# A change to a kernel

A Trainium2 kernel in raw Bass. Each change is traced through the code before it is run; then its result is given, and at the end why.

## The inputs

From the reference program:

~~~python
D_MODEL = 1024
BATCH = 1
SEQ = 1024
DEPTH = 1
CHUNK = 64
PLE_DIM = 256
NORM_EPS = 1e-6
NEG_INF = -1e30
GLA_HEADS = 4
GLA_DK = 128
GLA_DV = 256
GLA_GATE_RANK = 16
GLA_GATE_TEMP = 16.0
SWA_Q_HEADS = 16
SWA_KV_HEADS = 4
SWA_GROUP = SWA_Q_HEADS // SWA_KV_HEADS
SWA_HEAD_DIM = 64
SWA_WINDOW = 128
SWA_WINDOW_CHUNKS = SWA_WINDOW // CHUNK
PEER_HEADS = 8
PEER_NKEYS = 128
PEER_EXPERTS = PEER_NKEYS * PEER_NKEYS
PEER_QDIM = 256
PEER_HALF = PEER_QDIM // 2
PEER_TOPK = 16
PEER_TOKEN_BLOCK = 128
IN_SIZES = (GLA_HEADS * GLA_DK, GLA_HEADS * GLA_DK, GLA_HEADS * GLA_DV, GLA_HEADS * GLA_DV, GLA_GATE_RANK,
            SWA_Q_HEADS * SWA_HEAD_DIM, SWA_KV_HEADS * SWA_HEAD_DIM, SWA_KV_HEADS * SWA_HEAD_DIM)
IN_OFFSETS = tuple(sum(IN_SIZES[:i + 1]) for i in range(len(IN_SIZES) - 1))
IN_WIDTH = sum(IN_SIZES)
kernel_name = 'hybrid_gla_swa_peer_block'
_drawn_inputs = setup_inputs
def setup_inputs(seed: int = 0) -> dict:
    key = jax.random.key(seed)
    ks = jax.random.split(key, 24)
    f32 = jnp.float32
    L = DEPTH
    D = D_MODEL
    def nrm(k, shape, scale):
        return jax.random.normal(k, shape, f32) * scale
    def gain(k, shape):
        return 1.0 + 0.02 * jax.random.normal(k, shape, f32)
    return {
        'x': nrm(ks[0], (BATCH, SEQ, D), 1.0),
        'p': nrm(ks[1], (DEPTH, BATCH, SEQ, PLE_DIM), 1.0),
        'norm_mix': gain(ks[2], (L, D)),
        'w_in': nrm(ks[3], (L, D, IN_WIDTH), D ** -0.5),
        'w_gla_a2': nrm(ks[4], (L, GLA_GATE_RANK, GLA_HEADS * GLA_DK), GLA_GATE_RANK ** -0.5),
        'b_gla_a': 1.0 + nrm(ks[5], (L, GLA_HEADS * GLA_DK), 0.1),
        'gla_onorm': gain(ks[6], (L, GLA_DV)),
        'swa_sinks': nrm(ks[7], (L, SWA_Q_HEADS), 0.5),
        'w_gla_out': nrm(ks[8], (L, GLA_HEADS * GLA_DV, D), (GLA_HEADS * GLA_DV) ** -0.5),
        'w_swa_out': nrm(ks[9], (L, SWA_Q_HEADS * SWA_HEAD_DIM, D), (SWA_Q_HEADS * SWA_HEAD_DIM) ** -0.5),
        'w_branch_gate': nrm(ks[10], (L, D, 2 * D), D ** -0.5),
        'b_branch_gate': nrm(ks[11], (L, 2 * D), 0.02),
        'w_out': nrm(ks[12], (L, D, D), D ** -0.5),
        'norm_ffn': gain(ks[13], (L, D)),
        'peer_wq': nrm(ks[14], (L, D, PEER_HEADS * PEER_QDIM), D ** -0.5),
        'peer_subkeys': nrm(ks[15], (L, 2, PEER_NKEYS, PEER_HALF), PEER_HALF ** -0.5),
        'peer_u': nrm(ks[16], (L, PEER_EXPERTS, D), D ** -0.5),
        'peer_v': nrm(ks[17], (L, PEER_EXPERTS, D), 0.2),
        'norm_ple': gain(ks[18], (L, D)),
        'w_ple_gate': nrm(ks[19], (L, D, D), D ** -0.5),
        'w_ple_proj': nrm(ks[20], (L, PLE_DIM, D), PLE_DIM ** -0.5),
        'norm_final': gain(ks[21], (D,)),
    }
def setup_inputs(seed=0):
    import zlib
    import numpy as np
    out = dict(_drawn_inputs(seed))
    spreads = {}
    factors = {'norm_mix': 3.431,
     'b_gla_a': 2.963,
     'gla_onorm': 16.121,
     'swa_sinks': 64.0,
     'b_branch_gate': 8.0,
     'norm_ffn': 34.016,
     'norm_ple': 64.0,
     'norm_final': 7.544}
    for name, (base, spread) in spreads.items():
        noise = np.random.default_rng([zlib.crc32(name.encode()), seed]).standard_normal(out[name].shape)
        drawn = base * np.exp(spread * noise) if base else spread * noise
        out[name] = __import__('jax').numpy.asarray(drawn.astype(out[name].dtype))
    for name, factor in factors.items():
        out[name] = (out[name] * factor).astype(out[name].dtype)
    return out
~~~

## The kernel

This version passes the check below. Parts that the changes do not touch are left out, as marked.

~~~python
from contextlib import ExitStack
import numpy as np
import concourse.bass as bass
from concourse import mybir
ALU = mybir.AluOpType
ACT = mybir.ActivationFunctionType
AX = mybir.AxisListType
F32 = mybir.dt.float32
U32 = mybir.dt.uint32
P = 128
D = 1024
KT = D // P
SEQ = 1024
NTILE = SEQ // P
CHUNK = 64
EPS = 1e-6
GH, GDK, GDV, GRANK, GTEMP = 4, 128, 256, 16, 16.0
QH, KVH, HD = 16, 4, 64
GROUP = QH // KVH
BAND = 3 * CHUNK
FAR = 1e33
NH, NK, TOPK = 8, 128, 16
NHEAD = NTILE * NH
LOW = -3.0e38
SEGS = (1, 2, 2, 2, 1)
NSEG = len(SEGS)
TT = max(SEGS)
SEG = TT * P
AT = [sum(SEGS[:s]) for s in range(NSEG)]
PW = 256
RS = 3
DS = 3
TK = 11
NS = 10
HB = 2
STEPS = TOPK // 2
ROWS = NHEAD * TOPK
END = NHEAD * STEPS
PER_TILE = NH * STEPS
AHEAD = 2 * STEPS
ODD = tuple(range(1, TOPK, 2))
ON_PE = [(), ODD, ODD, ODD, ODD, ODD, ODD, ODD]
SPARE = 6
IS_PE = [at % TOPK in ON_PE[at // (NH * TOPK)] and at % (NH * TOPK) >= SPARE for at in range(ROWS)]
PE_UPTO, DVE_UPTO = [0], [0]
for _at in range(ROWS):
    PE_UPTO.append(PE_UPTO[-1] + IS_PE[_at])
    DVE_UPTO.append(DVE_UPTO[-1] + (not IS_PE[_at]))
GROUPS = ((0, 1), (2, 3), (4, 5), (6,), (7,))
HOST = {0: 2, 1: 3, 2: 4}
GUEST = {h: q for q, h in HOST.items()}
TAIL = ["T0", "T1", "pg0", "pg1", "pg2", "pg3", "pp", "T2"]
TILES_BY = [sum(len(g) for g in GROUPS[:q]) for q in range(len(GROUPS) + 1)]
def tiles_in(s, n):
    return len(GROUPS[s]) if n in TAIL else SEGS[s]
def front_names(s):
    tt = SEGS[s]
    names = ["nx", "hT0", "hT1", "ga", "gk0", "gk1", "la", "gv0", "gv1", "gv2", "gv3", "gq0", "gq1", "u0",
             "gr0", "gr1", "gr2", "gr3", "o0", "sk", "sv", "t0"]
    names += {1: ["sq0", "sq1", "lg0", "sq2", "ex0", "sq3", "va0", "bgg0", "lg1", "bgg1", "ex1", "glo0", "va1", "bgg2",
                  "glo1", "bgg3", "glo2", "bgs0", "glo3"],
              2: ["sq0", "o1", "sq1", "sq2", "t1", "sq3", "lg0", "bgg0", "ex0", "bgg1", "va0", "glo0", "lg1", "bgg2",
                  "ex1", "glo1", "va1", "bgg3", "lg2", "glo2", "ex2", "bgs0", "va2", "lg3", "glo3", "ex3", "bgs1",
                  "va3"],
              3: ["sq0", "o1", "sq1", "t1", "o2", "sq2", "t2", "lg0", "sq3", "ex0", "bgg0", "va0", "lg1", "bgg1",
                  "ex1", "glo0", "va1", "lg2", "bgg2", "ex2", "glo1", "va2", "lg3", "bgg3", "ex3", "glo2", "va3",
                  "lg4", "bgs0", "ex4", "va4", "lg5", "glo3", "ex5", "bgs1", "va5"]}[tt]
    names += (["bgs1"] if tt == 1 else []) + ["swo0", "bgs2", "swo1", "bgs3", "swo2", "swo3",
                                                     "wo0", "wo1", "wo2", "wo3", "rt", "hb0", "hb1", "wq0", "wq1"]
    if s in GUEST:
        names += ["T0", "wq2", "T1", "wq3", "pg0", "wq4", "pg1", "wq5", "pg2", "wq6", "pg3", "wq7", "pp", "wq8", "T2"]
    else:
        names += [f"wq{j}" for j in range(2, NH + 1)]
    return names
PIECES = ([f"{w}{c}" for w, n in (("gk", 2), ("gv", 4), ("gq", 2), ("gr", 4)) for c in range(n)] + ["sk", "sv"]
          + [f"{w}{c}" for w, n in (("sq", 4), ("bgg", 4), ("glo", 4), ("bgs", 4), ("swo", 4), ("wo", 4), ("wq", NH),
                                    ("pg", 4)) for c in range(n)] + ["pp"])
BEHIND = {"hT0": "nx", "la": "ga", "u0": "la", "o0": "u0", "t0": "o0", "o1": "t0", "t1": "o1", "o2": "t1", "t2": "o2",
          "T1": "T0", "T2": "pp", "wo0": "swo3", "rt": "wo3", "hb0": "rt", "bgg2": "glo0", "bgg3": "glo1",
          "bgs0": "glo2", "bgs1": "glo3", "bgs2": "swo0", "bgs3": "swo1", "swo2": "swo0", "swo3": "swo1",
          "glo2": "glo0", "glo3": "glo1"}
BEHIND.update({f"ex{b}": f"lg{b}" for b in range(2 * TT)})
BEHIND.update({f"va{b}": f"ex{b}" for b in range(2 * TT)})
BEHIND.update({f"lg{b + 1}": f"va{b}" for b in range(2 * TT - 1)})
def plan():
    found = []
    for s in range(NSEG):
        names = [(GUEST[s] if n in TAIL else s, n) for n in front_names(s)]
        last = [n for _, n in names].index("wq1")
        due = PER_TILE * AT[s] - AHEAD - 2
        begin = found[-1][0] + 1 if found else due - last
        at = {}
        for i, (of, n) in enumerate(names):
            step = begin + i * (due - begin) // last if i <= last else due + i - last
            step = max([step, *list(at.values())[-1:], at.get(BEHIND.get(n), step - 1) + 1])
            at[n] = step
            found.append((step, of, n))
    for q, tiles in enumerate(GROUPS):
        if q not in HOST:
            begin = max(found[-1][0] + 1, PER_TILE * (tiles[-1] + 1) + 4)
            found += [(begin + i, q, n) for i, n in enumerate(TAIL)]
    return found
PLAN = plan()
FIRST, LAST = PLAN[0][0], PLAN[-1][0] + 1
STEP_OF = {(s, n): at for at, s, n in PLAN}
AT_STEP = {}
for _at, _s, _n in PLAN:
    AT_STEP.setdefault(_at, []).append((_s, _n))
def feature_banks(tt):
    return [(0, 1)] if 2 * tt * P <= 512 else [(0,), (1,)]
def token_banks(tt):
    return [tuple(range(t, min(t + 2, tt))) for t in range(0, tt, 2)]
def bank_uses(s, n):
    tt = tiles_in(s, n)
    fb, tb = len(feature_banks(tt)), len(token_banks(tt))
    if n in ("hT0", "hT1", "hb0", "hb1"):
        return 2 * fb
    if n in ("t0", "t1", "t2"):
        return 2
    if n in ("ga", "la"):
# ... lines 121 to 129 left out
    if n in PIECES:
        return tb if n[:2] in ("gk", "gv", "gr", "wo", "pg") or n == "sv" else fb
    return 0
USES_END, _n = {}, 0
# ... lines 134 to 136 left out
def has_vector_part(s, n):
    if n[:2] == "wq":
        return n != "wq0"
    return n in ("nx", "ga", "la", "u0", "o0", "o1", "o2", "T0", "pp", "T2", "wo3", "rt") or (
        n in ("t0", "t1") and int(n[1]) + 1 < SEGS[s]) or n[:2] in ("lg", "ex") or n[:3] in ("glo", "swo")
VEC_ORDER, _n = {}, 0
for _, _s, _name in PLAN:
# ... lines 144 to 146 left out
LOADS = [((s, n), n, USES_END[s, n] - (len(token_banks(SEGS[s])) if n[:2] == "wq" and n != "wq0" else 0))
         for _, s, n in PLAN if n in PIECES]
BATCHES = [sum(2 * t for t in SEGS[:s]) for s in range(NSEG + 1)]
def seg_of(i):
    return max(s for s in range(NSEG) if AT[s] <= i)
class Count:
    def __init__(self):
        self.n = 0
    def next(self):
        self.n += 1
        return self.n
def build(nc, a, out):
    with ExitStack() as ctx:
        def sb(name, shape, dt=F32):
            return ctx.enter_context(nc.sbuf_tensor(name, shape, dt))
        def ps(name, shape):
            return ctx.enter_context(nc.psum_tensor(name, shape, F32))
        def sem(name):
            return ctx.enter_context(nc.semaphore(name))
        def dram(name, shape):
            return nc.dram_tensor(name, shape, F32, kind="Internal").ap()
# ... lines 168 to 191 left out
        def by_feature_tile(b):
            return b[:].rearrange("p (f n) -> p f n", f=KT)
        def by_token_tile(b):
            return b[:].rearrange("p (t n) -> p t n", t=TT)
# ... lines 196 to 210 left out
        HALF = 512 * TT
        loga = bufE[:, 0:HALF].rearrange("p (t n) -> p t n", t=TT)
        zs = bufE[:, HALF:2 * HALF].rearrange("p (t n) -> p t n", t=TT)
        otok = bufE[:, HALF:HALF + GH * GDV]
        junk_o = bufE[:, HALF + GH * GDV:HALF + GH * GDV + GDV] if TT > 2 else bufX[:, 2048:2048 + GDV]
        gates = bufE[:, 0:HALF].rearrange("p (b f n) -> p b f n", b=2, f=2)
        branch = bufE[:, HALF:2 * HALF].rearrange("p (b f n) -> p b f n", b=2, f=2)
# ... lines 218 to 236 left out
        sm = sb("sm", [P, 5, 2 * GROUP])
        uv = sb("uv", [P, NS, 2 * D])
        hbuf = sb("hbuf", [P, HB, D])
        acc = sb("acc", [P, 2, D])
        diag = sb("diag", [P, DS, P])
# ... lines 242 to 257 left out
        bank = ps("bank", [P, 2, 512])
        wide = ps("wide", [P, 4, 512])
# ... lines 260 to 267 left out
        vec_step = sem("vec_step")
# ... lines 269 to 274 left out
        u_full = sem("u_full")
# ... lines 276 to 280 left out
        gffn_in = sem("gffn_in")
        h_in = [sem(f"h_in{i}") for i in range(HB)]
        acc_in = [sem(f"acc_in{i}") for i in range(2)]
        topk_step = sem("topk_step")
        topk_exp = sem("topk_exp")
        share_step = sem("share_step")
        idx_ready = sem("idx_ready")
        uv_in = [sem(f"uv_in{i}") for i in range(NS)]
        dot_done = sem("dot_done")
        v_used_dve = sem("v_used_dve")
# ... lines 291 to 297 left out
        tp_in = sem("tp_in")
        gfin_in = sem("gfin_in")
        tail_out = sem("tail_out")
        consts = [(ident[:], a["ident"]), (tri[:], a["tri"]), (chunk_of[:], a["chunk_of"]),
                  (dist[:], a["dist"]), (iota16[:], a["iota16"].partition_broadcast(P)),
                  (g_mix[:], a["g_mix"]), (g_ple[:], a["g_ple"]), (g_on[:], a["g_on"]),
                  (b_bg[:], a["b_bg"]), (sinks[:], a["sinks"].partition_broadcast(P)),
                  (wga[:], a["wga"]),
                  (wa2[:], a["wa2"]), (subk[:], a["subk"])]
        CONST_READY = 16 * len(consts)
        SETUP = 5
        x_t = a["x"].rearrange("(t p) d -> p t d", p=P)
        out_t = out.rearrange("(t p) d -> p t d", p=P)
        uw = [wide[:, 2 * b:2 * b + 2, :].rearrange("p b (h n) -> p (b h) n", h=2) for b in range(2)]
        ow = uw[0]
        def vector_done(eng, now, s, n):
            assert STEP_OF[s, n] < STEP_OF[now], (now, s, n)
            eng.wait_ge(vec_done, VEC_ORDER[s, n])
        def last_batch(s):
            return 2 * SEGS[s] - 1
        block = ctx.enter_context(nc.Block())
        @block.sync
        def _(sp):
            def tiles(t, s):
                return t[AT[s]:AT[s] + SEGS[s]].rearrange("t p d -> p t d")
            def x_rows(s):
                return x_t[:, AT[s]:AT[s] + SEGS[s], :]
            loaded = Count()
            def weights_for(n):
                while loaded.n < len(LOADS) and STEP_OF[LOADS[loaded.n][0]] <= n:
                    m = loaded.next() - 1
                    _, name, _ = LOADS[m]
                    if m >= RS:
                        sp.wait_ge(bank_full, LOADS[m - RS][2])
                    sp.dma_start(slab[:, m % RS, :], a["slabs"][PIECES.index(name)]).then_inc(slab_in[m % RS], 16)
            def after_stage(at, s, n):
                if at == 1 and n == "bgs3":
                    sp.wait_ge(bank_full, USES_END[s, "bgs3"])
                    sp.dma_start(x1[:, 0:SEGS[s], :], x_rows(s)).then_inc(xres_in, 16)
                if at == 2 and n == "swo3":
                    sp.wait_ge(vec_done, VEC_ORDER[s, "swo3"])
                    sp.dma_start(g_ffn, a["g_ffn"].partition_broadcast(P)).then_inc(gffn_in, 16)
                if at == 2 and n == "wo3":
                    sp.wait_ge(vec_done, VEC_ORDER[s, "wo3"])
                    sp.dma_start(tiles(x1_d, s), x1[:, 0:SEGS[s], :]).then_inc(x1_out, 16)
                if at == 2 and n == "rt":
                    sp.wait_ge(vec_done, VEC_ORDER[s, "rt"])
                    sp.dma_start(tiles(h_d, s), h2[:, 0:SEGS[s], :]).then_inc(h_out, 16)
                if at == 1 and n == f"wq{NH}" and s + 1 < NSEG:
                    sp.wait_ge(bank_full, USES_END[s, n])
                    sp.dma_start(xs[:, 0:SEGS[s + 1], :], x_rows(s + 1)).then_inc(x_in, 16)
                if at == 0 and n == "T0":
                    tiles_of = GROUPS[s]
                    t0, tt = tiles_of[0], len(tiles_of)
                    if s in HOST:
                        sp.wait_ge(x1_out, 16 * (HOST[s] + 1))
                        sp.wait_ge(vec_done, VEC_ORDER[HOST[s], "rt"])
                    elif s - 1 in HOST:
                        sp.wait_ge(tail_out, 16 * s)
                    else:
                        sp.wait_ge(tail_out, 16 * s)
                    for t in tiles_of:
                        sp.wait_ge(x2_out[t % 2], 16 * (t // 2 + 1))
                    sp.dma_start(x2[:, 0:tt, :], x2_d[t0:t0 + tt].rearrange("t p d -> p t d")).then_inc(x2_in, 16)
                    if s in HOST:
                        sp.wait_ge(bank_full, USES_END[HOST[s], f"va{last_batch(HOST[s])}"])
                    sp.dma_start(tpT[:, :, 0:tt * P], a["pT"][:, :, t0 * P:(t0 + tt) * P]).then_inc(tp_in, 16)
                    sp.dma_start(g_fin, a["g_fin"].partition_broadcast(P)).then_inc(gfin_in, 16)
                if at == 2 and n == "T2":
                    sp.wait_ge(vec_done, VEC_ORDER[s, "T2"])
                    t0, tt = GROUPS[s][0], len(GROUPS[s])
                    sp.dma_start(out_t[:, t0:t0 + tt, :], x2[:, 0:tt, :]).then_inc(tail_out, 16)
            sp.dma_start(xs[:, 0:SEGS[0], :], x_rows(0)).then_inc(x_in, 16)
            for dst, src in consts:
                sp.dma_start(dst, src).then_inc(const_in, 16)
            for n in range(FIRST, LAST + 3):
                i, at = divmod(n + 10, PER_TILE)
                if at == 0 and 0 <= i < NTILE:
                    sp.wait_ge(x1_out, 16 * (seg_of(i) + 1))
                    if i >= 2:
                        sp.wait_ge(x2_out[i % 2], 16 * (i // 2))
                    sp.dma_start(acc[:, i % 2, :], x1_d[i]).then_inc(acc_in[i % 2], 16)
                i, at = divmod(n + (10 if HB > 1 else 0), PER_TILE)
                if at == 0 and 0 <= i < NTILE:
                    sp.wait_ge(h_out, 16 * (seg_of(i) + 1))
                    if i >= HB:
                        sp.wait_ge(dot_done, (i - HB + 1) * NH * TOPK)
                    sp.dma_start(hbuf[:, i % HB, :], h_d[i]).then_inc(h_in[i % HB], 16)
                i, at = divmod(n - 3, PER_TILE)
                if at == 0 and 1 <= i <= NTILE:
                    sp.wait_ge(x2_done, i)
                    sp.dma_start(x2_d[i - 1], acc[:, (i - 1) % 2, :]).then_inc(x2_out[(i - 1) % 2], 16)
                for at in range(3):
                    for s, name in AT_STEP.get(n - at, []):
                        after_stage(at, s, name)
                weights_for(n + 2)
            assert loaded.n == len(LOADS)
            sp.wait_ge(tail_out, 16 * len(GROUPS))
        @block.gpsimd
        def _(pool):
            for at in range(ROWS):
                g, k = divmod(at, TOPK)
                if k == 0:
                    pool.wait_ge(idx_ready, g + 1)
                if at >= NS:
                    if IS_PE[at - NS]:
                        pool.wait_ge(v_used_pe, PE_UPTO[at - NS + 1])
                    else:
                        pool.wait_ge(v_used_dve, DVE_UPTO[at - NS + 1])
                nc.gpsimd.indirect_dma_start(
                    out=uv[:, at % NS, :], out_offset=None, in_=a["uv"],
                    in_offset=bass.IndirectOffsetOnAxis(ap=idx[:, g % 4, k:k + 1], axis=0)
                    ).then_inc(uv_in[at % NS], 16)
        @block.tensor
        def _(pe):
            mm = nc.tensor.matmul
            used = Count()
            pieces = Count()
            def bank_for():
                n = used.next() - 1
                if n >= 2:
                    pe.wait_ge(emptied, n - 1)
                return bank[:, n % 2, :]
            def emptied_through(s, n):
                pe.wait_ge(emptied, USES_END[s, n])
            def next_piece():
                n = pieces.next() - 1
                pe.wait_ge(slab_in[n % RS], 16 * (n // RS + 1))
                return slab[:, n % RS, :].rearrange("p (k n) -> p k n", k=KT)
            def turned(src, f0, tt):
                for f in range(f0, f0 + 4, 2):
                    for gs in feature_banks(tt):
                        b = bank_for()
                        for g in gs:
                            for t in range(tt):
                                c0 = ((g - gs[0]) * tt + t) * P
                                m = nc.tensor.transpose(b[:, c0:c0 + P], src[:, t, (f + g) * P:(f + g) * P + P],
                                                        ident[:])
                        m.then_inc(bank_full, 1)
            def by_feature(src, tt):
                w = next_piece()
                for gs in feature_banks(tt):
                    b = bank_for()
                    for g in gs:
                        if g:
                            add_rows()
                        o = b[:, (g - gs[0]) * tt * P:(g - gs[0] + 1) * tt * P]
                        for k in range(KT):
                            m = mm(o, w[:, k, g * P:g * P + P], src(k), start=(k == 0), stop=(k == KT - 1))
                    m.then_inc(bank_full, 1)
            def by_token(src, tt):
                w = next_piece()
                for ts in token_banks(tt):
                    b = bank_for()
                    for t in ts:
                        if t:
                            add_rows()
                        c0 = (t - ts[0]) * PW
                        for k in range(KT):
                            m = mm(b[:, c0:c0 + PW], src[:, k, t * P:t * P + P], w[:, k, :],
                                   start=(k == 0), stop=(k == KT - 1))
                    m.then_inc(bank_full, 1)
            def features(src, tt):
                return lambda k: src[:, k, 0:tt * P]
            def u_of(t):
                for half in range(2):
                    r0 = half * CHUNK
                    for h in range(GH):
                        m = mm(uw[half][:, h, :], kdec[r0:r0 + CHUNK, t, h * GDK:h * GDK + GDK],
                               gv[r0:r0 + CHUNK, t, h * GDV:h * GDV + GDV], start=True, stop=True)
                    m.then_inc(u_full, 1)
            def o_of(t):
                for half in range(2):
                    r0 = half * CHUNK
                    c0 = t * P + r0
                    for h in range(GH):
                        m = mm(ow[r0:r0 + CHUNK, h, :], gqT[:, h, c0:c0 + CHUNK], state[:, half, h, :],
                               start=True, stop=True)
                m.then_inc(o_full, 1)
            def turn_o():
                for odd in range(2):
                    b = bank_for()
                    for j in range(4):
                        f = 2 * j + odd
                        m = nc.tensor.transpose(b[:, j * P:j * P + P], otok[:, f * P:f * P + P], ident[:])
                    m.then_inc(bank_full, 1)
            def logits(batch):
                t = batch // 2
                for e in range(2):
                    g = 2 * (batch % 2) + e
                    r0 = (g % 2) * HD
                    for j in range(GROUP):
                        o = wide[:, 2 * e + j // 2, (j % 2) * BAND:(j % 2) * BAND + BAND]
                        m = mm(o, sqT[r0:r0 + HD, (g // 2) * GROUP + j, t * P:t * P + P],
                               skT[r0:r0 + HD, g // 2, t * P:t * P + BAND], start=True, stop=True)
                m.then_inc(logit_full, 1)
            def values(batch):
                t = batch // 2
                for e in range(2):
                    g = 2 * (batch % 2) + e
                    r0 = (g % 2) * HD
                    for half in range(2):
                        b = bank_for()
                        for j in range(2):
                            for blk in range(2):
                                c0 = (2 * j + blk) * P
                                m = nc.tensor.transpose(b[:, c0:c0 + P], probs[:, GROUP * e + 2 * half + j,
                                                                              blk * P:blk * P + P], ident[:])
                        m.then_inc(bank_full, 1)
                    pe.wait_ge(emptied, used.n)
                    b = bank_for()
                    for blk in range(2):
                        m = mm(b[r0:r0 + HD, :], sv[:, t + blk, g * HD:g * HD + HD], pT[:, :, blk, :],
                               start=(blk == 0), stop=(blk == 1))
                    m.then_inc(bank_full, 1)
            def stage(s, n):
                tt, now = tiles_in(s, n), (s, n)
                kind, c = (n[:-1], int(n[-1])) if n[-1].isdigit() else (n, 0)
                if n not in PIECES or n in ("glo0", "swo0", "wo0", "wq0", "pg0"):
                    add_rows()
                if kind == "hT":
                    if c == 0:
                        pe.wait_ge(scaled, AT[s] + tt)
                    turned(xs, 4 * c, tt)
                elif n == "ga":
                    emptied_through(s, "hT1")
                    b = bank_for()
                    for k in range(KT):
                        m = mm(b[0:GRANK, 0:tt * P], wga[:, k, :], hT[:, k, 0:tt * P], start=(k == 0), stop=(k == KT - 1))
                    m.then_inc(bank_full, 1)
                    pe.wait_ge(emptied, used.n)
                    for t in range(tt):
                        mm(bank_for(), aT[:, t * P:t * P + P], wa2[:], start=True, stop=True).then_inc(bank_full, 1)
                elif kind in ("gk", "gv", "gr") or n == "sv":
                    by_token(hT, tt)
                elif kind in ("gq", "sq", "bgg", "bgs") or n == "sk":
                    by_feature(features(hT, tt), tt)
                elif n == "la":
                    vector_done(pe, now, s, "ga")
                    b = bank_for()
                    for t in range(tt):
                        for h in range(GH):
                            c0 = (h * tt + t) * 2
                            m = mm(b[:, c0:c0 + 2], loga[:, t, h * GDK:h * GDK + GDK], chunk_of[:],
                                   start=True, stop=True)
                    m.then_inc(bank_full, 1)
                    for t in range(tt):
                        mm(bank_for(), tri[:], loga[:, t, :], start=True, stop=True).then_inc(bank_full, 1)
                elif n == "u0":
                    emptied_through(s, "gv3")
                    vector_done(pe, now, s, "la")
                    u_of(0)
                elif kind == "o":
                    emptied_through(s, "gq1")
                    vector_done(pe, now, s, "t0" if c else "u0")
                    o_of(c)
                elif kind == "t":
                    vector_done(pe, now, s, f"o{c}")
                    turn_o()
                    if c + 1 < tt:
                        u_of(c + 1)
                elif kind == "lg":
                    emptied_through(s, "sq3" if c % 2 else "sq1")
                    if c == 0:
                        vector_done(pe, now, s, f"o{tt - 1}")
                    else:
                        vector_done(pe, now, s, f"lg{c - 1}")
                    logits(c)
                elif kind == "va":
                    vector_done(pe, now, s, f"ex{c}")
                    values(c)
                elif kind == "glo":
                    if c == 0:
                        emptied_through(s, f"t{tt - 1}")
                    by_feature(lambda k: yglT[:, k, 0:tt, :], tt)
                elif kind == "swo":
                    if c == 0:
                        emptied_through(s, f"va{last_batch(s)}")
                    by_feature(features(yswT, tt), tt)
                elif kind == "wo":
                    if c == 0:
                        vector_done(pe, now, s, "swo3")
                    by_token(mT, tt)
                elif kind == "hb":
                    if c == 0:
                        vector_done(pe, now, s, "rt")
                    turned(h2, 4 * c, tt)
                elif kind == "wq":
                    if c == 0:
                        emptied_through(s, "hb1")
                    asked = used.n
                    if c < NH:
                        by_feature(features(h2T, tt), tt)
                    if c:
                        pe.wait_ge(emptied, asked)
                        for ts in token_banks(tt):
                            b = bank_for()
                            for t in ts:
                                for f in range(2):
                                    c0 = (t - ts[0]) * PW + f * P
                                    m = mm(b[:, c0:c0 + P], pq[:, (c - 1) % 2, f, t * P:t * P + P],
                                           subk[:, f, :], start=True, stop=True)
                            m.then_inc(bank_full, 1)
                elif n == "T1":
                    pe.wait_ge(tail_scaled, TILES_BY[s + 1])
                    for f in range(0, KT, 4):
                        turned(tn, f, tt)
                elif kind == "pg":
                    if c == 0:
                        emptied_through(s, "T1")
                    by_token(thT, tt)
                elif n == "pp":
                    w = next_piece().rearrange("p k n -> p (k n)").rearrange("p (k n) -> p k n", k=2)
                    pe.wait_ge(tp_in, 16 * (s + 1))
                    for q in range(2):
                        for t in range(tt):
                            b = bank_for()
                            for k in range(2):
                                m = mm(b, tpT[:, k, t * P:t * P + P], w[:, k, q * 512:q * 512 + 512],
                                       start=(k == 0), stop=(k == 1))
                            m.then_inc(bank_full, 1)
            def add_row(at):
                i = at // (NH * TOPK)
                m = PE_UPTO[at]
                first, last = PE_UPTO[i * NH * TOPK], PE_UPTO[(i + 1) * NH * TOPK] - 1
                if m == first and i:
                    pe.wait_ge(x2_done, i)
                pe.wait_ge(diag_done, m + 1)
                pe.wait_ge(uv_in[at % NS], (at // NS + 1) * 16)
                for c in range(2):
                    ins = mm(ysum[:, c, :], diag[:, m % DS, :], uv[:, at % NS, D + c * 512:D + c * 512 + 512],
                             start=(m == first), stop=(m == last))
                ins.then_inc(v_used_pe, 1)
            due = []
            def add_rows():
                while due:
                    add_row(due.pop(0))
            pe.wait_ge(const_in, CONST_READY)
            pe.wait_ge(setup, SETUP)
            for n in range(FIRST, LAST + 1):
                due += [at for at in (2 * (n - 2), 2 * (n - 2) + 1) if 0 <= at < ROWS and IS_PE[at]]
                for s, name in AT_STEP.get(n, []):
                    stage(s, name)
                    assert used.n == USES_END[s, name], (s, name)
                add_rows()
        @block.scalar
        def _(act):
            fn = nc.scalar.activation
            used = Count()
            squares = Count()
            gate_ops = Count()
            def full():
                n = used.next()
                act.wait_ge(bank_full, n)
                return bank[:, (n - 1) % 2, :]
            def copied(dst, src, **kw):
                fn(dst, src, kw.pop("func", ACT.Copy), **kw).then_inc(emptied, 1)
            def square_sums(out, pieces):
                for src, dst in pieces:
                    if squares.n:
                        act.wait_ge(squared, squares.n)
                    squares.next()
                    fn(out[:, 0:src.shape[-1]], src, ACT.Square, accum_out=dst).then_inc(squared, 1)
                act.wait_ge(squared, squares.n)
            def root(dst, src, width):
                fn(dst, src, ACT.Sqrt, bias=eps[:], scale=1.0 / width).then_inc(root_done, 1)
            def pair(dst, f, tt, **kw):
                for gs in feature_banks(tt):
                    copied(dst[:, f + gs[0]:f + gs[-1] + 1, 0:tt * P],
                           full()[:, 0:len(gs) * tt * P].rearrange("p (f n) -> p f n", f=len(gs)), **kw)
            def rows(dst, c, tt, **kw):
                for ts in token_banks(tt):
                    copied(dst[:, ts[0]:ts[-1] + 1, c * PW:c * PW + PW],
                           full()[:, 0:len(ts) * PW].rearrange("p (t n) -> p t n", t=len(ts)), **kw)
            def scaled_pair(dst, f, tt, gain):
                for gs in feature_banks(tt):
                    b = full()
                    for g in gs:
                        m = fn(dst[:, f + g, 0:tt * P], b[:, (g - gs[0]) * tt * P:(g - gs[0] + 1) * tt * P], ACT.Copy,
                               scale=gain[:, f + g:f + g + 1])
                    m.then_inc(emptied, 1)
            def sigmoids(slot, f, b0, tt):
                for gs in feature_banks(tt):
                    b = full()
                    for g in gs:
                        m = fn(gates[:, slot, g, 0:tt * P], b[:, (g - gs[0]) * tt * P:(g - gs[0] + 1) * tt * P],
                               ACT.Sigmoid, bias=b_bg[:, b0 + f + g:b0 + f + g + 1])
                    m.then_inc(emptied, 1)
            def window_exps():
                for j in range(2 * GROUP):
                    fn(probs[:, j, CHUNK:256], probs[:, j, CHUNK:256], ACT.Exp, bias=sm[:, 1, j:j + 1],
                       accum_out=sm[:, 3, j:j + 1]).then_inc(window_exp, 1)
                fn(sm[:, 4, :], sm[:, 2, :], ACT.Exp).then_inc(window_exp, 1)
            def window_out(batch):
                t = batch // 2
                for e in range(2):
                    g = 2 * (batch % 2) + e
                    r0 = (g % 2) * HD
                    for half in range(2):
                        copied(pT[:, 2 * half:2 * half + 2, :, :].rearrange("p j b n -> p (j b) n"),
                               full().rearrange("p (j n) -> p j n", n=P))
                    copied(yswT[r0:r0 + HD, (g // 2) * GROUP:(g // 2) * GROUP + GROUP, t * P:t * P + P],
                           full()[r0:r0 + HD, :].rearrange("p (j n) -> p j n", j=GROUP))
            def turn_o(t):
                for odd in range(2):
                    copied(yglT[:, odd:8:2, t, :], full().rearrange("p (f n) -> p f n", f=4),
                           scale=g_on[:, odd:odd + 1])
            def ring_free(now, s, i):
                if i >= 2:
                    vector_done(act, now, s, f"glo{i - 2}" if i < 6 else f"swo{i - 6}")
            def stage(s, n):
                tt, now = tiles_in(s, n), (s, n)
                kind, c = (n[:-1], int(n[-1])) if n[-1].isdigit() else (n, 0)
                if n == "nx":
                    act.wait_ge(x_in, 16 * (s + 1))
                    square_sums(junk, [(xs[:, t, :], stat_x[:, 0, t:t + 1]) for t in range(tt)])
                    root(stat_x[:, 1, 0:tt], stat_x[:, 0, 0:tt], D)
                elif kind == "hT":
                    if c == 0:
                        vector_done(act, now, s, "nx")
                        for t in range(tt):
                            fn(xs[:, t, :], xs[:, t, :], ACT.Copy, scale=stat_x[:, 2, t:t + 1]).then_inc(scaled, 1)
                        if s:
                            act.wait_ge(x1_out, 16 * s)
                        if s - 1 in GUEST:
                            act.wait_ge(tail_out, 16 * (GUEST[s - 1] + 1))
                    for f in range(4 * c, 4 * c + 4, 2):
                        scaled_pair(hT, f, tt, g_mix)
                elif n == "ga":
                    if s:
                        vector_done(act, now, s - 1, f"wq{NH}")
                    copied(aT[0:GRANK, 0:tt * P], full()[0:GRANK, 0:tt * P])
                    for t in range(tt):
# ... lines 731 to 750 left out
                elif kind == "gr":
                    if c == 0 and s:
                        act.wait_ge(h_out, 16 * s)
                    rows(gr, c, tt, func=ACT.Silu)
                elif kind == "o":
                    if c:
                        vector_done(act, now, s, f"o{c - 1}")
                    act.wait_ge(o_full, AT[s] + c + 1)
                    square_sums(junk_o, [(ow[:, h, :], gstat[:, 0, h:h + 1]) for h in range(GH)])
# ... lines 760 to 768 left out
                elif kind == "bgg":
                    ring_free(now, s, c)
                    sigmoids(c % 2, 2 * c, 0, tt)
                elif kind == "ex":
                    vector_done(act, now, s, f"lg{c}")
                    window_exps()
                elif kind == "va":
                    window_out(c)
                elif kind == "glo":
                    ring_free(now, s, c)
                    pair(branch[:, c % 2], 0, tt)
                elif kind == "bgs":
                    ring_free(now, s, 4 + c)
                    sigmoids(c % 2, 2 * c, KT, tt)
                elif kind == "swo":
                    ring_free(now, s, 4 + c)
                    pair(branch[:, c % 2], 0, tt)
                elif kind == "wo":
                    rows(h2, c, tt)
                elif n == "rt":
                    vector_done(act, now, s, "wo3")
                    root(stat_h[:, 1, 0:tt], stat_h[:, 0, 0:tt], D)
                elif kind == "hb":
                    for f in range(4 * c, 4 * c + 4, 2):
                        pair(h2T, f, tt)
                elif kind == "wq":
                    if c < NH:
                        pair(pq[:, c % 2], 0, tt)
                    if c:
                        if c >= 3:
                            vector_done(act, now, s, f"wq{c - 2}")
                        rows(ysc[:, (c - 1) % 2], 0, tt)
                elif n == "T0":
# ... lines 802 to 804 left out
                elif n == "T1":
                    vector_done(act, now, s, "T0")
                    if s in HOST:
                        act.wait_ge(h_out, 16 * (HOST[s] + 1))
                    elif s:
                        vector_done(act, now, s - 1, "T2")
                    for t in range(tt):
                        fn(tn[:, t, :], x2[:, t, :], ACT.Copy, scale=stat_t[:, 2, t:t + 1]).then_inc(tail_scaled, 1)
# ... lines 813 to 820 left out
                elif n == "T2":
                    vector_done(act, now, s, "pp")
                    root(stat_t[:, 1, TT:TT + tt], stat_t[:, 0, TT:TT + tt], D)
            def peer_exp(m):
                act.wait_ge(topk_step, TK * m + 6)
                if m >= 4:
                    act.wait_ge(wts_done, STEPS * (m - 3))
                fn(gexp[:, m % 4, :], tv[:], ACT.Exp, bias=negmax[:], accum_out=gsum[:, m % 4, :]).then_inc(topk_exp, 1)
            def gelu(n):
                g, at = divmod(n, STEPS)
                part = dots[:, g % 3, 2 * at:2 * at + 2]
                act.wait_ge(dot_done, 2 * n + 2)
                fn(part, part, ACT.Gelu_apprx_tanh).then_inc(gelu_done, 1)
            def diagonal(at):
                g, k = divmod(at, TOPK)
                m = PE_UPTO[at]
                act.wait_ge(wts_done, at // 2 + 1)
                if m >= DS:
                    act.wait_ge(v_used_pe, m - DS + 1)
                fn(diag[:, m % DS, :], ident[:], ACT.Copy, scale=dots[:, g % 3, k:k + 1]).then_inc(diag_done, 1)
            act.wait_ge(const_in, CONST_READY)
            act.wait_ge(setup, SETUP)
            for n in range(FIRST, LAST + 1):
                for at in (2 * (n - 2), 2 * (n - 2) + 1):
                    if 0 <= at < ROWS and IS_PE[at]:
                        diagonal(at)
                if 0 <= n - 1 < END:
                    gelu(n - 1)
                g, at = divmod(n, STEPS)
                if at == 4 and 0 <= g + 2 < NHEAD:
                    peer_exp(g + 2)
                for s, name in AT_STEP.get(n - 1, []):
# ... lines 853 to 855 left out
        def _(dve):
# ... lines 857 to 860 left out
            def step(ins):
                steps.next()
                ins.then_inc(vec_step, 1)
            def settle():
                if steps.n:
                    dve.wait_ge(vec_step, steps.n)
            def inverse(dst, src):
                dve.wait_ge(root_done, roots.next())
                step(v.reciprocal(dst, src))
            def states(s, t):
                for half in range(2):
                    settle()
                    dve.wait_ge(u_full, 2 * (AT[s] + t) + half + 1)
                    for h in range(GH):
                        step(v.scalar_tensor_tensor(
                            out=state[:, half, h, :], in0=state[:, 1 - half, h, :],
                            scalar=dec[:, h, 2 * t + half:2 * t + half + 1], in1=uw[half][:, h, :],
                            op0=ALU.mult, op1=ALU.add))
            def gated_o(t):
                inverse(gstat[:, 2, :], gstat[:, 1, :])
                settle()
                for h in range(GH):
                    step(v.scalar_tensor_tensor(
                        out=otok[:, h * GDV:h * GDV + GDV], in0=ow[:, h, :], scalar=gstat[:, 2, h:h + 1],
                        in1=gr[:, t, h * GDV:h * GDV + GDV], op0=ALU.mult, op1=ALU.mult))
            def biased(s, batch):
                dve.wait_ge(logit_full, BATCHES[s] + batch + 1)
                first = s == 0 and batch < 2
                if batch == 0:
                    dve.wait_ge(emptied, USES_END[s, f"t{SEGS[s] - 1}"])
                    step(v.memset(probs[:, :, 0:CHUNK], 0.0))
                else:
                    dve.wait_ge(emptied, USES_END[s, f"va{batch - 1}"])
                hd0 = (batch % 2) * 2 * GROUP
                for j in range(2 * GROUP):
                    slope = 2.0 ** (-8.0 * (hd0 + j + 1) / QH)
                    step(v.scalar_tensor_tensor(
                        out=probs[:, j, CHUNK:256], in0=dist[:, 0 if first else 1, :], scalar=-slope,
                        in1=wide[:, j // 2, (j % 2) * BAND:(j % 2) * BAND + BAND], op0=ALU.mult, op1=ALU.add))
                settle()
# ... lines 901 to 906 left out
            def normed_probs(s, batch):
                dve.wait_ge(window_exp, WEXP * (BATCHES[s] + batch + 1))
                step(v.tensor_tensor(sm[:, 3, :], sm[:, 3, :], sm[:, 4, :], ALU.add))
                settle()
                step(v.reciprocal(sm[:, 4, :], sm[:, 3, :]))
                settle()
                step(v.tensor_tensor(probs[:, :, CHUNK:256], probs[:, :, CHUNK:256],
                                     sm[:, 4, :].unsqueeze(2).broadcast_to([P, 2 * GROUP, BAND]), ALU.mult))
            def largest(s, h):
                lists = []
                for t in range(SEGS[s]):
                    for half in range(2):
                        lists.append((vals[:, t, h, half, :], lidx[:, t, h, half, :],
# ... lines 920 to 931 left out
            def stage(s, n):
                tt = tiles_in(s, n)
                kind, c = (n[:-1], int(n[-1])) if n[-1].isdigit() else (n, 0)
                if bank_uses(s, n):
                    dve.wait_ge(emptied, USES_END[s, n])
# ... lines 937 to 942 left out
                elif n == "la":
                    step(v.tensor_tensor(kdec[:, 0:tt, :], kdec[:, 0:tt, :], loga[:, 0:tt, :], ALU.mult))
                elif n == "u0":
                    states(s, 0)
                elif kind == "t":
# ... lines 948 to 958 left out
                elif kind == "swo":
                    part = (slice(None), slice(0, 2), slice(0, tt * P))
                    mp = mT[:, 2 * c:2 * c + 2, 0:tt * P]
                    step(v.tensor_tensor(branch[:, c % 2][part], branch[:, c % 2][part], gates[:, c % 2][part],
                                         ALU.mult))
                    if c == 0 and s + 1 < NSEG:
                        step(v.tensor_copy(skT[:, :, 0:CHUNK], skT[:, :, tt * P:tt * P + CHUNK]))
                        step(v.tensor_copy(sv[:, 0, :], sv[:, tt, :]))
# ... lines 967 to 1005 left out
            def topk(m, j):
# ... lines 1007 to 1038 left out
                elif j == 9:
                    ins = v.tensor_tensor(hot[:], hot[:], lidf[:].unsqueeze(2).broadcast_to([P, 2, TOPK, TOPK]), ALU.mult)
                else:
                    ins = v.tensor_reduce(picked[:].rearrange("p q k -> p (q k)"),
                                          hot[:].rearrange("p q k i -> p (q k) i"), AX.X, ALU.add)
                ins.then_inc(topk_step, 1)
            def numbers(m):
                dve.wait_ge(topk_step, TK * (m + 1))
                if m >= 4:
                    dve.wait_ge(v_used_pe, PE_UPTO[(m - 3) * TOPK])
                    dve.wait_ge(v_used_dve, DVE_UPTO[(m - 3) * TOPK])
                v.scalar_tensor_tensor(out=idx[:, m % 4, :], in0=picked[:, 0, :], scalar=float(NK),
                                       in1=picked[:, 1, :], op0=ALU.mult, op1=ALU.add).then_inc(idx_ready, 1)
            def topk_at(n, at):
                m, within = divmod(2 * n + at, TOPK)
                if 0 <= m + 2 < NHEAD:
                    if within < TK:
                        topk(m + 2, within)
                    elif within == TK:
                        numbers(m + 2)
            def dot(at):
                g, k = divmod(at, TOPK)
                i = g // NH
                if at % (NH * TOPK) == 0:
                    dve.wait_ge(h_in[i % HB], 16 * (i // HB + 1))
                if g >= 3 and k == 0:
                    dve.wait_ge(diag_done, PE_UPTO[(g - 2) * TOPK])
                dve.wait_ge(uv_in[at % NS], (at // NS + 1) * 16)
                row = uv[:, at % NS, 0:D]
                v.scalar_tensor_tensor(out=row, in0=row, scalar=1.0, in1=hbuf[:, i % HB, :], op0=ALU.mult, op1=ALU.mult,
                                       accum_out=dots[:, g % 3, k:k + 1]).then_inc(dot_done, 1)
            def shares(m, j):
                if j == 0:
                    dve.wait_ge(topk_exp, m + 1)
                    v.reciprocal(ginv[:, m % 2, :], gsum[:, m % 4, :]).then_inc(share_step, 1)
                else:
                    dve.wait_ge(share_step, 2 * m + 1)
                    v.tensor_scalar(gexp[:, m % 4, :], gexp[:, m % 4, :], ginv[:, m % 2, :], None, ALU.mult
                                    ).then_inc(share_step, 1)
            def weights(n):
                g, at = divmod(n, STEPS)
                part = slice(2 * at, 2 * at + 2)
                dve.wait_ge(gelu_done, n + 1)
                dve.wait_ge(share_step, 2 * g + 2)
                v.tensor_tensor(dots[:, g % 3, part], dots[:, g % 3, part], gexp[:, g % 4, part], ALU.mult
                                ).then_inc(wts_done, 1)
            def add_row(at):
                g, k = divmod(at, TOPK)
                i = g // NH
                m = DVE_UPTO[at]
                dve.wait_ge(wts_done, at // 2 + 1)
                if m:
                    dve.wait_ge(v_used_dve, m)
                if m == DVE_UPTO[i * NH * TOPK]:
                    dve.wait_ge(acc_in[i % 2], 16 * (i // 2 + 1))
                row = acc[:, i % 2, :]
                v.scalar_tensor_tensor(out=row, in0=uv[:, at % NS, D:2 * D], scalar=dots[:, g % 3, k:k + 1], in1=row,
                                       op0=ALU.mult, op1=ALU.add).then_inc(v_used_dve, 1)
            def second_residual(i):
                last = (i + 1) * NH * TOPK
                dve.wait_ge(v_used_dve, DVE_UPTO[last])
                if PE_UPTO[last] == PE_UPTO[last - NH * TOPK]:
                    dve.sem_inc(x2_done, 1)
                else:
                    dve.wait_ge(v_used_pe, PE_UPTO[last])
                    halves = acc[:, i % 2, :].rearrange("p (c n) -> p c n", c=2)
                    v.tensor_tensor(halves, halves, ysum[:], ALU.add).then_inc(x2_done, 1)
# ... lines 1106 to 1112 left out
            for n in range(FIRST, LAST + 1):
                for at in range(2):
                    if 0 <= n < END:
                        dot(2 * n + at)
                    if at == 0 and 0 <= n - 1 < END:
                        weights(n - 1)
                    topk_at(n, at)
                for at in (2 * (n - 1), 2 * (n - 1) + 1):
                    if 0 <= at < ROWS and not IS_PE[at]:
                        add_row(at)
                for s, name in AT_STEP.get(n - 1, []):
                    if has_vector_part(s, name):
                        stage(s, name)
                g, at = divmod(n, STEPS)
                if at >= 6 and 0 <= g + 2 < NHEAD:
                    shares(g + 2, at - 6)
                i, at = divmod(n - 2, PER_TILE)
                if at == 0 and 1 <= i <= NTILE:
                    second_residual(i - 1)
WEXP = 2 * GROUP + 1
def shape_tables():
    q = np.arange(P)[:, None]
    k = np.arange(P)[None, :]
    tri = ((q // CHUNK == k // CHUNK) & (q > k)).astype(np.float32)
    chunk_of = (q // CHUNK == np.arange(2)[None, :]).astype(np.float32)
    col = np.arange(BAND)[None, :]
    near = (col // CHUNK == q // CHUNK) | (col // CHUNK == q // CHUNK + 1)
    far = np.abs(q - (col - CHUNK)).astype(np.float32)
    later = np.where(near, far, FAR).astype(np.float32)
    first = np.where(near & (col >= CHUNK), far, FAR).astype(np.float32)
    return {"ident": np.eye(P, dtype=np.float32), "tri": tri, "chunk_of": chunk_of,
            "dist": np.stack([first, later], 1), "iota16": np.arange(TOPK, dtype=np.float32)}
def kernel(**inputs):
# ... lines 1146 to 1148 left out
    def feature_major(g, n):
        return np.ascontiguousarray(g.reshape(n, P).T)
    def by_rows(w):
        return w.reshape(-1, P, w.shape[1]).transpose(1, 0, 2).reshape(P, -1)
    w = a["w_in"][0]
    at = np.cumsum([0, 512, 512, 1024, 1024, GRANK, 1024, 256, 256])
# ... lines 1155 to 1162 left out
    for n, name in enumerate(PIECES):
        if name == "pp":
            slabs[n] = by_rows(a["w_ple_proj"][0])
        else:
            kind, c = (name[:-1], int(name[-1])) if name[-1].isdigit() else (name, 0)
            slabs[n] = by_rows(parts[kind][:, c * PW:c * PW + PW])
    arrays = {
# ... lines 1170 to 1181 left out
    aps = {k: nc.dram_tensor(f"in_{k}", v.shape, F32, kind="ExternalInput").ap() for k, v in arrays.items()}
    out = nc.dram_tensor("out_0", (SEQ, D), F32, kind="ExternalOutput").ap()
# ... lines 1184 to 1187 left out
~~~

## The check

Each version is built for the chip and then run in the instruction-level simulator with its race detector on. The run must end, and the outputs must be finite and agree with the reference within bounds. A version can fail by a data race, a semaphore race, a deadlock, NaN or inf, wrong values, a read of memory that it has not written, or a refusal by the build. The simulator fills memory that was never written with NaN and refuses most reads of bytes that still belong to an earlier tile.

## Change 1, to the kernel above

~~~diff
--- before.py
+++ after.py
@@ -22,7 +22,7 @@
 NH, NK, TOPK = 8, 128, 16
 NHEAD = NTILE * NH
 LOW = -3.0e38
-SEGS = (1, 2, 2, 2, 1)
+SEGS = (1, 2, 3, 2)
 NSEG = len(SEGS)
 TT = max(SEGS)
 SEG = TT * P
@@ -31,8 +31,8 @@
 RS = 3
 DS = 3
 TK = 11
-NS = 10
-HB = 2
+NS = 8
+HB = 1
 STEPS = TOPK // 2
 ROWS = NHEAD * TOPK
 END = NHEAD * STEPS
@@ -46,8 +46,8 @@
 for _at in range(ROWS):
     PE_UPTO.append(PE_UPTO[-1] + IS_PE[_at])
     DVE_UPTO.append(DVE_UPTO[-1] + (not IS_PE[_at]))
-GROUPS = ((0, 1), (2, 3), (4, 5), (6,), (7,))
-HOST = {0: 2, 1: 3, 2: 4}
+GROUPS = ((0, 1), (2, 3, 4), (5, 6), (7,))
+HOST = {0: 2, 1: 3}
 GUEST = {h: q for q, h in HOST.items()}
 TAIL = ["T0", "T1", "pg0", "pg1", "pg2", "pg3", "pp", "T2"]
 TILES_BY = [sum(len(g) for g in GROUPS[:q]) for q in range(len(GROUPS) + 1)]
~~~

### Trace

1. The diff, in order.
   - `SEGS` (1,2,2,2,1) becomes (1,2,3,2). NSEG is 4, TT is 3 and SEG is 384; this touches every TT-sized buffer and the bank splits.
   - `NS` 10→8 touches the `uv` slots and `uv_in`. `HB` 2→1 touches the `hbuf` slots, `h_in`, and the SP step of the load.
   - `GROUPS` and `HOST` make the tail groups (0,1), (2,3,4), (5,6), (7); groups 0 and 1 ride in segments 2 and 3. This touches `x2`, `tn`, `thT`, `tpT` and `tail_out`.

2. Plan by hand, with AT = 0,1,3,6.
   - Segment 0: due -18, ends at -11.
   - Segment 1: begins -10, due 46, ends 53, as before.
   - Segment 2: begins 54, due 174. It has 73 names up to wq1, about 1.67 steps each, and with its guest it ends at 189.
   - Segment 3: begins 190, due 366, ends 381.
   - Group 2 begins at max(382, 452) = 452, group 3 at 516.

3. Do the guests have their tiles? Group 0 has T0 at 175; tile 1's residual is at step 130 and its store at 131. Group 1 has T0 at 367, with tile 4 stored at 323. Group 2 has T0 at 452, with tile 6 stored at 451. Each T0 also waits on `x2_out[t % 2]`; for t=2 the target is 32, for t=4 it is 48. The acc load of tile 4 already waits for 32, so tile 4's increment cannot stand in for tile 2's.

4. Bank widths for tt=3. `feature_banks(3)` is [(0,),(1,)], 384 columns each; `token_banks(3)` is [(0,1),(2,)], 512 and 256. The first bank of `ga` takes 384 columns and that of `la` 24. All stay inside 512. `bank_uses` is partly left out; its printed tail agrees with two uses per piece, and PE asserts `used.n`.

5. Names for tt=3: the table has all sq, bgg, glo, bgs0/1, lg0..5, ex and va. Does each `vector_done` find an earlier step? lg0 needs o2: t2 is BEHIND o2 and precedes lg0. bgg2 is behind glo0, bgs0 behind glo2, bgs1 behind glo3. swo0 needs glo2, which comes well before it. The asserts hold.

6. `bufE` has HALF = 1536. `otok` is 1536..2560 and `junk_o` now 2560..2816, within 3072 and apart from each other. `junk_o` overlaps `branch` slot 1 of the previous segment, whose reader swo3 precedes `vector_done(act, now, s - 1, f"wq{NH}")` in ga. That closes it.

7. `HB` = 1. SP loads `hbuf` at n = 64i, after `sp.wait_ge(dot_done, i * 128)`, which covers every dot of tile i-1. DVE waits `h_in[0]` for 16(i+1), with a single load in flight. So there is neither an overwrite nor an ambiguous count.

8. Could the late load deadlock? DVE at 64i waits on SP at 64i. SP at 64i-1 runs `weights_for(64i+1)`, waiting for piece m-3. That blocks only if piece m-3 sits at 64i with ACT or DVE work that needs the new dots. Near n=0 in segment 1, gq1 is at 0 and its m-3 is gv2 at -3. Near 64, 128, 192 the density is below one name per step, so m-3 lies at least three steps back. The dot wait itself needs DVE step 64i-1, whose slabs were requested earlier. No cycle.

9. `NS` = 8. The load of row 2n+1 needs row 2n-7 consumed; PE does that at iteration n-2, DVE sooner. ACT's iteration n+1 needs `gelu(n)`, hence row 2n+1, while PE may stand in stage n; iteration n-2 is already behind it. DVE's iteration n+1 needs row 2n-5, PE iteration n-1, also behind. `at % NS` and `at // NS` agree in every user.

10. `vals` reuse: head 47's topk and numbers run at steps 360..365, and segment 3's wq1 vector part at 367. The body of `topk` is partly left out; this spacing of due against AT equals that of the other segments.

11. acc loads: tile 3 at n=182 waits `x1_out` 48; wo3 of segment 2 is near 165, so the DMA is issued before the wait. Tile 6 at 374 is likewise safe.

12. Space: `uv` frees 16 KiB and `hbuf` 4 KiB. Every TT-sized buffer grows, but their allocations (bufE and others) are left out, so the total cannot be formed. The freed 20 KiB roughly matches five 4 KiB-per-tile buffers. This stays the main open risk, with the aliases of `tpT` and `thT` also unseen.

13. Weighing: no ordering fault in the printed lines. The riskiest new access is the single `hbuf` slot, closed by the `dot_done` wait and `h_in`. The forecast is a pass, with a build refusal for space as the main alternative.

Verdict before the run: it passes the check (chance of passing: 76 in 100).

### Result

The version failed with a data race.

~~~text
PsumBankConflict: PSUM bank conflict (core 0): DVE READ(wide) and the earlier PE WRITE(wide) both use PSUM bank 2, partitions 0-31, and nothing orders them: the earlier instruction is PE instruction #2232 and engine DVE is only synchronized with PE instructions through #2222.
Prior Instruction I-7480 :  PE Matmult out=[dt.float32@wide_set+256:[[2048, 64], [1, 256]]] in=[dt.float32@state_set+256:[[2048, 128], [1, 256]], dt.float32@bufX_set+2176:[[3072, 128], [1, 64]]] start_tensor_calc=True stop_tensor_calc=True tile_size=(128, 64) tile_position=(0, 0) 
Current Instruction I-18116 : DVE TensorScalarPtr wait:S[u_full]>=11 out=[dt.float32@state_set:[[2048, 128], [1, 256]]] in=[dt.float32@state_set+1024:[[2048, 128], [1, 256]], dt.float32@dec_set+4:[[24, 128], [1, 1]], dt.float32@wide_set:[[2048, 128], [1, 256]]] op0=AluOpType.mult reverse0=False op1=AluOpType.add reverse1=False apply_transpose=False is_tensor_scalar_addr=False is_scalar_tensor_tensor=True is_tensor_tensor_scan=False negate_second_output=False  update:S[vec_step]++1
~~~

## Trying a fix

The DVE instruction waits for `u_full` 11, which `states` forms as 2 * (3 + 2) + 0 + 1: segment 2, tile 2, half 0, reading `uw[0]`. The earlier PE write, #2232, targets the same bank through `ow = uw[0]`. It fits `o_of(2)`: 64 rows out, `state_set+256` in, which is head 1 of half 0. DVE computes tile 2's states in stage `t1`, but PE's `o2` waits on `"t0" if c else "u0"`. That name is right only for `o1`. So `o2` may overwrite U and read `state` before `t1`'s vector part. The 3 in `SEGS` creates the first `o2`. A repair must make `o{c}` wait for `t{c - 1}`; the PE wait guards both buffers. The other printed `o` and `t` waits already follow their index.

~~~diff
--- before.py
+++ after.py
@@ -550,5 +550,5 @@
                 elif kind == "o":
                     emptied_through(s, "gq1")
-                    vector_done(pe, now, s, "t0" if c else "u0")
+                    vector_done(pe, now, s, f"t{c - 1}" if c else "u0")
                     o_of(c)
                 elif kind == "t":
~~~

`has_vector_part` includes `t1` in a three-tile segment, and `BEHIND` puts `o2` at a later step than `t1`, so the assertion in `vector_done` holds. `o2` then follows both halves of `states`, closing the bank conflict and the early read of `state`. `o1` keeps its wait on `t0`. The new wait, like that one, names a stage at an earlier step, so a deadlock is unlikely. The build finished, so space is settled; the main risk is a later fault in left-out three-tile lines or tail aliases. Chance of passing: 77 in 100.

The patched version passed the check.

The run confirms that `o2` after `t1` closes the fault under this check; the patched version was not run on a chip. The patch cures it: the two waits differ only at c = 2, and all of the change stays. It gives up the overlap of `o2` with the `t1` vector part, which was the fault. "already follow their index" is not exact: `emptied_through(s, "gq1")` names a fixed stage, rightly, since `gqT` serves every c. The `t` branch of the vector engine's `stage` is left out: that stage `t1` computes tile 2's states is inferred from `has_vector_part` and from PE's `u_of(c + 1)` in stage `t`, and the passing run agrees with it.

## Why change 1 failed

The deciding rule is the message's bank conflict. The Trainium skill's PSUM page says hardware does not arbitrate a PE write against a VectorE read in one bank and quadrant, so a chip could raise `PSUM_COLLISION` or use overwritten products (not run).

Before the change no segment had more than two tiles, so only c = 0 and c = 1 existed, and each of the two fixed names was exact.

The trace in hindsight. Step 5 is where the fault was missed, though its statements about the plan hold. It asked "Does each `vector_done` find an earlier step?" and accepted that the named stage is earlier in the plan. It never asked whether that stage is the last DVE reader of the bytes. It named `o2` and `t2` for three tiles but did not evaluate `"t0" if c else "u0"` at c = 2.

The printed code showed the shared bank: `ow = uw[0]` and the `uw` input in `states`. `emptied_through(s, "gq1")` is no substitute, since it concerns earlier bank uses.

Step 4 covered the widths in `bank` only, and no step followed `wide`. Step 13's "no ordering fault in the printed lines" was therefore false. The plan arithmetic in step 2 and the piece positions in step 8 recount correctly. The risks that step 12 left open, space and the unseen aliases, did not come about: the patched version passed the check.

To carry over. When a change lets an index take new values, evaluate every wait that names a fixed stage at each new value. Check that it, together with the other waits before the access, covers the last conflicting use of the shared bytes or PSUM bank, not merely some earlier stage.
